# A change to a kernel

A Trainium2 kernel in raw Bass. Each change is traced through the code before it is run; then its result is given, and at the end why.

## The inputs

From the reference program:

~~~python
D_MODEL = 1024
BATCH = 1
SEQ = 256
DEPTH = 2
RET_HEADS = 4
RET_QK_DIM = 128
RET_V_DIM = 256
RET_CHUNK = 128
SB_HEADS = 8
SB_HEAD_DIM = 128
SB_BLOCK = 128
D_FF = 4 * D_MODEL
ROPE_BASE = 10000.0
NORM_EPS = 1e-6
GN_EPS = 1e-5
RET_QK = RET_HEADS * RET_QK_DIM
RET_V = RET_HEADS * RET_V_DIM
SB_W = SB_HEADS * SB_HEAD_DIM
IN_SIZES = (RET_QK, RET_QK, RET_V, RET_V, SB_W, SB_W, SB_W, D_MODEL, D_MODEL)
D_IN = RET_QK * 2 + RET_V * 2 + SB_W * 3 + D_MODEL * 2
DEPTH_2 = 1
D_MIX = D_MODEL
POOL_WINDOWS = (2, 4, 8, 16)
POOL_GROUPS = len(POOL_WINDOWS)
POOL_CH = 64
POOL_WIDTH = POOL_GROUPS * POOL_CH
MAX_WIN = max(POOL_WINDOWS)
HGRN_WIDTH = D_MIX - POOL_WIDTH
HGRN_HEAD_DIM = 128
HGRN_HEADS = HGRN_WIDTH // HGRN_HEAD_DIM
CHUNK = 64
D_FF_2 = 4 * D_MODEL
RMS_EPS = 1e-5
IN_WIDTH = POOL_WIDTH + 4 * HGRN_WIDTH
_drawn_inputs = setup_inputs
def setup_inputs(seed=0):
    out = dict(first_inputs(seed))
    for name, value in second_inputs(seed + 1).items():
        if name != "x":
            out[name + "_2"] = value
    return out
def setup_inputs(seed=0):
    import zlib
    import numpy as np
    out = dict(_drawn_inputs(seed))
    spreads = {}
    factors = {'hgrn_norm_g_2': 2.67}
    for name, (base, spread) in spreads.items():
        noise = np.random.default_rng([zlib.crc32(name.encode()), seed]).standard_normal(out[name].shape)
        drawn = base * np.exp(spread * noise) if base else spread * noise
        out[name] = __import__('jax').numpy.asarray(drawn.astype(out[name].dtype))
    for name, factor in factors.items():
        out[name] = (out[name] * factor).astype(out[name].dtype)
    return out
~~~

## The kernel

This version passes the check below. Parts that the changes do not touch are left out, as marked.

~~~python
import math
from contextlib import ExitStack
import numpy as np
import concourse.bass as bass
from concourse import mybir
F32 = mybir.dt.float32
F32R = mybir.dt.float32r
U32 = mybir.dt.uint32
U8 = mybir.dt.uint8
ALU = mybir.AluOpType
ACT = mybir.ActivationFunctionType
P = 128
D = 1024
T = 256
TILES = T // P
KT = D // P
DEPTH = 2
HALF = 512
RET_H, SB_H, HG_H = 4, 8, 6
CAUSAL = T + P
SB_SCALE = P ** -0.5
CHUNK = 64
LEVELS = (64, 32, 16, 8, 4, 2, 1)
WINDOWS = (2, 4, 8, 16)
PAD = 16
GATE_FLOOR = -40.0
NEVER = -1e9
NORM_EPS, RMS_EPS, GN_EPS = 1e-6, 1e-5, 1e-5
SLOTS = 4
AHEAD = 3
MIX_PIECES, MLP_PIECES, MIX2_PIECES = 44, 32, 17
LAYER_PIECES = MIX_PIECES + MLP_PIECES
FF_PAIRS = MLP_PIECES // 2
MIX_USES, MLP_USES, MIX2_USES = 36, FF_PAIRS, 13
LAYER_USES = MIX_USES + MLP_USES
ALL_PIECES = DEPTH * LAYER_PIECES + MIX2_PIECES + MLP_PIECES
class Place:
    def __init__(self, fixed, *terms):
        self.fixed = fixed + sum(reg * stride for reg, stride in terms if isinstance(reg, int))
        self.terms = tuple(t for t in terms if not isinstance(t[0], int))
    def __add__(self, n):
        return Place(self.fixed + n, *self.terms)
    def slot(self, n):
        assert all(stride % n == 0 for _, stride in self.terms)
        return self.fixed % n
    def count(self, more=0, per=1):
        v = self.fixed // per + more
        for reg, stride in self.terms:
            v = reg * (stride // per) + v
        return v
def constants():
    f = np.float32
    half = P // 2
# ... lines 54 to 63 left out
    before = (s < t).astype(f)
# ... lines 65 to 82 left out
def build(nc, x, w_in, p_ret, p_sb, w_out, w_up, w_down, g_mix, g_mlp, g_final, norm_mix_g_2, w_in_2, pool_w_2,
# ... lines 84 to 86 left out
    with ctx:
        SLAB = 206 * 1024
        slab = ctx.enter_context(nc.sbuf_tensor("slab", [P, SLAB], U8))
        base = slab_base(nc, SLAB)
        at = [0]
        def place(name, shape, dtype, offset=None):
            size = int(np.prod(shape[1:])) * mybir.dt.size(dtype)
            if offset is None:
                offset = at[0]
                at[0] += -(-size // 32) * 32
            assert offset + size <= SLAB, (name, offset + size - SLAB)
            return nc.alloc_sbuf_tensor_at(name, shape, dtype, offset=base + offset)
        PIECE = 2048
        HALVES = slice(0, PIECE // 2), slice(PIECE // 2, PIECE)
# ... lines 101 to 104 left out
        xs = place("xs", [P, TILES, D], F32)
        hT = place("hT", [P, KT, 2 * T], F32R)
        gain = place("gain", [P, 2, D], F32)
        htok_at = at[0]
        htok = place("htok", [P, TILES, D], F32)
# ... lines 110 to 112 left out
        wide_scale = place("wide_scale", [P, 2], F32)
# ... lines 114 to 117 left out
        rstd = place("rstd", [P, 2], F32)
# ... lines 119 to 163 left out
        wide = place("wide", [P, TILES, D], F32, squares_at)
# ... lines 165 to 185 left out
        LB_LOGIT, LB_EXP, LB, ONE_LESS, HNORM, PSCALE, LB_INV, LB_P = range(8)
        ps = ctx.enter_context(nc.psum_tensor("ps", [P, 8, HALF], F32))
        def sem(name):
            return ctx.enter_context(nc.semaphore(name))
        raw_in = [sem(f"raw_in{i}") for i in range(SLOTS)]
        hi_ready = sem("hi_ready")
        lo_ready = sem("lo_ready")
        piece_used = sem("piece_used")
        pair_act = sem("pair_act")
        pair_free = sem("pair_free")
        consts_in, masks_in = sem("consts_in"), sem("masks_in")
        x_in = [sem("x_in0"), sem("x_in1")]
        ident_in = sem("ident_in")
        gain_in = [sem("gain_in0"), sem("gain_in1")]
        small_set = sem("small_set")
        x_ready = sem("x_ready")
        sq_ready = sem("sq_ready")
        wide_ready, wide_sq_ready, wide_step = (sem(n) for n in ("wide_ready", "wide_sq_ready", "wide_step"))
        mean_ready = sem("mean_ready")
        rstd_ready = sem("rstd_ready")
        h_ready = sem("h_ready")
        h_hi, h_lo, row_sq, row_mean, row_ready = (sem(n) for n in ("h_hi", "h_lo", "row_sq", "row_mean", "row_ready"))
        h_turned = sem("h_turned")
        out_full = sem("out_full")
        down_full = sem("down_full")
# ... lines 211 to 217 left out
        ret_scores, ret_decayed, ret_out, ret_copied, ret_mean, ret_centred, ret_squared, ret_var = (
            sem(n) for n in ("ret_scores", "ret_decayed", "ret_out", "ret_copied", "ret_mean", "ret_centred",
                             "ret_squared", "ret_var"))
# ... lines 221 to 242 left out
        out_sent = sem("out_sent")
        block = ctx.enter_context(nc.Block())
        MIXER = [(name, i) for name, n in (("sbv", 4), ("sbq", 4), ("sbk", 4), ("rq", 2), ("rk", 2),
# ... lines 246 to 250 left out
        def mixer_piece(k):
            return MIXER[k]
        def mixer_use(k):
            return sum(1 for name, i in MIXER[:k] if name not in ("sbv", "rv") or i % 2)
        def use_of(name, i, L):
            return Place(mixer_use(MIXER.index((name, i))), (L, LAYER_USES))
        BY_TILE = [(0, 0), (0, 1), (1, 0), (1, 1)]
        def token_bank(t, c):
            return 4 + 2 * t + c
        GATES = {"rg": 0, "ga": 4, "gb": 8}
        def stages(k):
            todo = []
            for name, at_piece in (("sb_after", 9), ("sb_out", 11), ("sb_rest", 8), ("sb_logs", 7), ("sb_scores", 6)):
                for p in range(SB_H // 2):
                    if k == at_piece + 3 * p:
                        todo.append((name, p))
            if k in (18, 19):
                todo.append(("rotate", k - 18))
            for name, at_piece in (("ret_var", 27), ("ret_mean", 25), ("ret_out", 23), ("ret_scores", 21)):
                for h in range(RET_H):
                    if k == at_piece + 2 * h:
                        todo.append((name, h))
            return todo
        def mixer2_piece(k):
            for name, n in (("f", 3), ("q", 3), ("pool", 1), ("v", 3), ("g", 3), ("wout", 4)):
                if k < n:
                    return name, k
                k -= n
        PAIRS = [("diag", 0), ("diag", 1)] + [("level", n) for n in range(len(LEVELS))] + [("cross", 0)]
        UNITS = len(LEVELS) + 1
        UNIT_SLOT = 13
        OUT_SLOT = UNIT_SLOT + UNITS
        FIRST_UNITS, LAST_UNITS = UNIT_SLOT // 2, OUT_SLOT // 2 - 1
        def units_beside(k):
            return [s - UNIT_SLOT for s in (2 * k + 1, 2 * k + 2) if 0 <= s - UNIT_SLOT < UNITS]
        def gated_beside(k):
            return {11: (0,), 12: (1, 2)}.get(k, ())
        def firsts(u):
            return u + 1 if u < len(LEVELS) - 1 else u
        @block.sync
        def _(sp):
            def piece_in(piece, source):
                sp.wait_ge(piece_used, piece.count(1))
                s = piece.slot(SLOTS)
                d = raw[:, s, :].rearrange("p (k c) -> p k c", k=source.shape[1])
                sp.dma_start(d, source).then_inc(raw_in[s], 16)
            def gain_load(n, source, read=None):
                sp.wait_ge(*(read or (h_ready, n.count(1) * 4)))
                sp.dma_start(gain[:, n.slot(2), :], source.partition_broadcast(P)).then_inc(gain_in[n.slot(2)], 16)
            def across(w, column):
                return w.rearrange("(k p) c -> p k c", p=P)[:, :, column:column + 256]
            def along(w, row, column):
                return w.rearrange("(k p) c -> p k c", p=P)[:, row:row + 4, column:column + HALF]
            def mlp_loads(piece, up, down, beside=None):
                ups = up.rearrange("(k p) (i c) -> i p k c", p=P, c=256)
                downs = down.rearrange("(i k p) c -> i p k c", p=P, k=2)
# ... lines 307 to 319 left out
            def x_load(t):
                sp.dma_start(xs[:, t, :], xt[t]).then_inc(x_in[t], 16)
            x_load(0)
            gain_load(Place(0), g_mix[0])
            sp.dma_start(sq_c[:, 0, :], square[:, 0]).then_inc(ident_in, 16)
            for L in range(DEPTH):
                for k in range(MIX_PIECES):
# ... lines 327 to 341 left out
                    if k == 3 and L == 0:
                        sp.dma_start(sq_c[:, 1:5, :], square[:, 1:5]).then_inc(masks_in, 16)
                        sp.dma_start(mask_c[:, :], mask).then_inc(masks_in, 16)
                    if k == 5:
                        gain_load(Place(2 * L + 1), g_mlp[L])
                    if k == 6:
                        gain_load(Place(2 * L + 2), (g_mix[1], g_final)[L])
                    if k == 8 and L == 0:
                        sp.dma_start(rope_c[:, :, :], rope).then_inc(consts_in, 16)
                        sp.dma_start(decay_c[:, :, :], decay).then_inc(consts_in, 16)
                    if k == 12 and L == 1:
                        sp.dma_start(levels_c[:, :, :], levels).then_inc(cols_in, 16)
                        for row, part, n in ((LB_LOGIT, hgrn_lb_logits_2, HG_H), (HNORM, hgrn_norm_g_2, HG_H),
                                             (PSCALE, pool_scale_2, 2)):
                            sp.dma_start(hcol[:, row, 0:n], part[0].rearrange("(h p) -> p h", p=P),
                                         allow_slow_non_contiguous=True).then_inc(cols_in, 16)
                    if k == 16 and L == 1:
                        sp.wait_ge(pool_w_zero, 1)
                        for g in range(len(WINDOWS)):
                            lo = 64 * (g % 2)
                            sp.dma_start(pool_w[lo:lo + 64, g // 2, lo:lo + 64], pool_w_2[0, g]).then_inc(pool_w_in, 16)
                mlp_loads(Place(MIX_PIECES, (L, LAYER_PIECES)), w_up[L], w_down[L],
                          (lambda: gain_load(Place(5), norm_mix_g_2[0])) if L else None)
            first = DEPTH * LAYER_PIECES
            for k in range(MIX2_PIECES):
# ... lines 367 to 372 left out
                    gain_load(Place(6), norm_mlp_g_2[0], (x_ready, 4 * 6))
                if k == 3:
                    sp.wait_ge(x_ready, 4 * 6)
                    sp.dma_start(restart_c[:, :], restart).then_inc(consts2_in, 16)
                    sp.dma_start(counts_c[:, :, :], counts).then_inc(consts2_in, 16)
            mlp_loads(Place(first + MIX2_PIECES), w_up_2[0], w_down_2[0])
            gain_load(Place(7), final_norm_g_2, (h_ready, 8 + 4 * 5))
            ot = out.rearrange("b (n p) d -> (b n) p d", p=P)
            for t in range(TILES):
                sp.wait_ge(h_ready, 8 + 4 * 6 + 2 * (t + 1))
                sp.dma_start(ot[t], htok[:, t, :]).then_inc(out_sent, 16)
            sp.wait_ge(out_sent, 16 * TILES)
        @block.tensor
        def _(pe):
            def mm(o, lhsT, rhs, start, stop):
                return pe.matmul(o, lhsT, rhs, start=start, stop=stop)
            def split_ready(piece):
                pe.wait_ge(lo_ready, piece.count(1))
                s = piece.slot(SLOTS)
                return w_hi[:, s, :], w_lo[:, s, :]
            def across(piece, use, moving, between=None):
                hi, lo = split_ready(piece)
                pe.wait_ge(pair_free, use.count(1))
                for m in range(2):
                    bank = ps[:, 2 * use.slot(2) + m, :]
                    for k in range(KT):
                        c = k * 256 + m * P
                        mm(bank, hi[:, c:c + P], moving[:, k, :], k == 0, False)
                        last = mm(bank[:, T:2 * T], lo[:, c:c + P], moving[:, k, 0:T], False, k == KT - 1)
                    if m == 0 and between:
                        between()
                last.then_inc(piece_used, 1)
            def three(o, stationary, t, hi, lo, start, stop):
                a, b = stationary[:, t * P:(t + 1) * P], stationary[:, T + t * P:T + (t + 1) * P]
                mm(o, a, hi, start, False)
                mm(o, a, lo, False, False)
                return mm(o, b, hi, False, stop)
            def turn_tile(n, t, c):
                pe.wait_ge(h_ready, n.count(0) * 4 + (8 + 2 * t + c + 1))
                for k in range(4):
                    last = pe.transpose(ps[:, token_bank(t, c), k * P:(k + 1) * P],
                                        htok[:, t, c * HALF + k * P:c * HALF + (k + 1) * P], ident)
                last.then_inc(h_turned, 1)
            def hi_products(piece, use, t):
                pe.wait_ge(hi_ready, piece.count(1) * 2)
                if t == 0:
                    pe.wait_ge(pair_free, use.count(1))
                tokens = slice(t * P, (t + 1) * P)
                for m in range(2):
                    bank = ps[:, 2 * use.slot(2) + m, :].rearrange("p (s t) -> p s t", s=2)
                    for k in range(KT):
                        both = hT[:, k, :].rearrange("p (s t) -> p s t", s=2)
                        mm(bank[:, :, tokens], w_hi[:, piece.slot(SLOTS), k * 256 + m * P:k * 256 + (m + 1) * P],
                           both[:, :, tokens], t == 0 and k == 0, False)
            def lo_products(piece, use):
                pe.wait_ge(lo_ready, piece.count(1))
                for m in range(2):
                    bank = ps[:, 2 * use.slot(2) + m, T:2 * T]
                    for k in range(KT):
                        last = mm(bank, w_lo[:, piece.slot(SLOTS), k * 256 + m * P:k * 256 + (m + 1) * P],
                                  hT[:, k, 0:T], False, k == KT - 1)
                last.then_inc(piece_used, 1)
            def across_by_token(n, piece, use, between):
                turned_at = n.count(0) * 4
                pe.wait_ge(h_lo, turned_at + 2)
                hi_products(piece, use, 0)
                between()
                hi_products(piece + 1, use + 1, 0)
                pe.wait_ge(h_lo, turned_at + 4)
                for j in range(2):
                    hi_products(piece + j, use + j, 1)
                    lo_products(piece + j, use + j)
            def down_products(piece, slot, t, c, first, last_one):
                hi, lo = split_ready(piece)
                for k in range(2):
                    w = slice(k * D + c * HALF, k * D + (c + 1) * HALF)
                    last = three(ps[:, 4 + 2 * t + c, :], uT[:, slot, k, :], t, hi[:, w], lo[:, w],
                                 first and k == 0, last_one and k == 1)
                return last
            def down(piece, i, first, slot):
                pe.wait_ge(u_lo, i.count(1))
                for t, c in BY_TILE:
                    last = down_products(piece, slot, t, c, first, False)
                last.then_inc(piece_used, 1)
            def mlp(n, stage, piece, use):
                turn_tile(n, 1, 0)
                across_by_token(n, piece, use, lambda: turn_tile(n, 1, 1))
                down(piece + 2, Place(0, *stage), True, 0)
                with pe.Fori(0, (FF_PAIRS - 4) // 2) as i:
                    here = Place(piece.fixed + 3, *piece.terms, (i, 4))
                    up = Place(use.fixed + 2, *use.terms, (i, 2))
                    for j in range(2):
                        across(here + 2 * j, up + j, hT)
                        down(here + (2 * j + 1), Place(1 + j, *stage, (i, 2)), False, (1 + j) % 2)
                across(piece + 27, use + 14, hT)
                across(piece + 28, use + 15, hT)
                down(piece + 29, Place(13, *stage), False, 1)
                pe.wait_ge(u_lo, Place(15, *stage).count(1))
                for t in range(TILES):
                    for c in range(2):
                        last = down_products(piece + 30, 0, t, c, False, False)
                    if t == 1:
                        last.then_inc(piece_used, 1)
                    for c in range(2):
                        last = down_products(piece + 31, 2, t, c, False, True)
                        if (t, c) != BY_TILE[-1]:
                            last.then_inc(down_full, 1)
                last.then_inc(piece_used, 1)
            def out_products(piece, i, t, moving):
                hi, lo = split_ready(piece)
                for k in range(4):
                    w = slice(k * HALF, (k + 1) * HALF)
                    last = three(ps[:, 4 + 2 * t + i % 2, :], moving[:, 4 * (i // 2) + k, :], t, hi[:, w], lo[:, w],
                                 i < 2 and k == 0, i >= 2 and k == 3)
                return last
            def out_piece(piece, i, moving=hT):
                for t in range(TILES):
                    last = out_products(piece, i, t, moving)
                last.then_inc(piece_used, 1)
            def out_by_token(n, piece, moving=hT):
                out_products(piece, 2, 0, moving).then_inc(out_full, 1)
                out_products(piece + 1, 3, 0, moving).then_inc(out_full, 1)
                turn_tile(n, 0, 0)
                out_products(piece, 2, 1, moving).then_inc(piece_used, 1)
                turn_tile(n, 0, 1)
                out_products(piece + 1, 3, 1, moving).then_inc(piece_used, 1)
            def causal(bank, lhs0, lhs1, rhs):
                mm(bank[:, 0:T], lhs0, rhs, True, True)
                return mm(bank[:, T:CAUSAL], lhs1, rhs[:, P:T], True, True)
            pe.wait_ge(ident_in, 16)
            for L in range(DEPTH):
# ... lines 504 to 506 left out
                def stage(name, i):
# ... lines 508 to 566 left out
                    elif name == "ret_var":
                        pe.wait_ge(ret_summed, head.count(1) * 2)
                        mm(ps[:, 7, 0:T], mean_w, rsq[:, 0, :], True, True).then_inc(ret_var, 1)
                for k in range(MIX_PIECES):
                    kind, i = mixer_piece(k)
                    piece = Place(k, (L, LAYER_PIECES))
                    use = Place(mixer_use(k), (L, LAYER_USES))
                    if kind in ("sbv", "rv"):
                        def products(j, t, half):
                            hi, lo = split_ready(piece + j)
                            row = i % 2 + j
                            for kk in (2 * half, 2 * half + 1):
                                w = slice(kk * HALF, (kk + 1) * HALF)
                                last = three(ps[:, 2 * use.slot(2) + t, :], hT[:, 4 * row + kk, :], t, hi[:, w], lo[:, w],
                                             row == 0 and kk == 0, row == 1 and kk == 3)
                            return last
# ... lines 583 to 613 left out
                    else:
                        if kind == "pret":
                            pe.wait_ge(ret_lo, Place(RET_H - 1, (L, RET_H)).count(1))
                        if kind == "psb":
                            pe.wait_ge(sb_lo, Place(3, (L, 4)).count(1))
                        across(piece, use, {"pret": retT, "psb": sbT}.get(kind, hT))
                    for s in stages(k):
                        stage(*s)
                mlp(Place(1, (L, 2)), ((L, FF_PAIRS),), Place(MIX_PIECES, (L, LAYER_PIECES)),
                    Place(MIX_USES, (L, LAYER_USES)))
            first, use0 = DEPTH * LAYER_PIECES, DEPTH * LAYER_USES
            turn_tile(Place(4), 0, 0)
            turn_tile(Place(4), 0, 1)
            def turn_other():
                turn_tile(Place(4), 1, 0)
                turn_tile(Place(4), 1, 1)
            across_by_token(Place(4), Place(first), Place(use0), turn_other)
            def pairs(n):
                kind, i = PAIRS[n]
                if n >= 2:
                    pe.wait_ge(pairs_placed, n - 1)
                o = ps[:, 4 + 2 * (n % 2):6 + 2 * (n % 2), :].rearrange("p b c -> p (b c)")
                if kind == "diag":
                    for j in range(6):
                        h, t = divmod(6 * i + j, 2)
                        c = slice(t * P, (t + 1) * P)
                        last = mm(o[:, j * P:(j + 1) * P], hk[:, h, c], hq[:, h, c], True, True)
                elif kind == "level":
                    m = LEVELS[i]
                    if m > 1:
                        pe.wait_ge(x_first, firsts(i))
                    pe.wait_ge(x_second, i + 1)
                    for j in range(HG_H * TILES):
                        tokens = slice((j % 2) * P, (j % 2 + 1) * P)
                        side = (hz, hlog)[i % 2][:, j // 2, tokens]
                        rhs = side.rearrange("p (b two m) -> p b two m", two=2, m=m)[:, :, 1, :]
                        last = mm(o[:, j * CHUNK:(j + 1) * CHUNK].rearrange("p (b m) -> p b m", m=m),
                                  side if m > 1 else hk[:, j // 2, tokens], rhs, True, True)
                else:
                    pe.wait_ge(x_first, firsts(len(LEVELS)))
                    pe.wait_ge(x_second, len(LEVELS) + 1)
                    side = (hz, hlog)[len(LEVELS) % 2]
                    for h in range(HG_H):
                        last = mm(o[:, h * P:(h + 1) * P], side[:, h, 0:P], side[:, h, P:T], True, True)
                last.then_inc(pairs_full, 1)
            def slot(n):
                if n == UNIT_SLOT:
                    pe.wait_ge(f_k, 3)
                    pe.wait_ge(silu_done, 3)
                    pairs(0)
                    pairs(1)
                if 0 <= n - UNIT_SLOT < UNITS:
                    pairs(2 + n - UNIT_SLOT)
                if n == OUT_SLOT:
                    pe.wait_ge(pairs_placed, len(PAIRS))
                    for r in range(3):
                        for j in range(2):
                            h = 2 * r + j
                            o, c = ps[:, 4 + r, j * T:(j + 1) * T], slice(h * P, (h + 1) * P)
                            mm(o[:, 0:P], hv[:, 0, c], st[:, 2 * h, :], True, True)
                            mm(o[:, P:T], hv[:, 0, c], cross[:, h, :], True, False)
                            last = mm(o[:, P:T], hv[:, 1, c], st[:, 2 * h + 1, :], False, True)
                        last.then_inc(o_full, 1)
                if n == OUT_SLOT + 1:
                    pe.wait_ge(pool_step, 9)
                    pe.wait_ge(pool_w_in, 16 * len(WINDOWS))
                    for b in range(2):
                        last = mm(ps[:, 7, b * T:(b + 1) * T], pool_w[:, b, :], pmix[:, b, :], True, True)
                    last.then_inc(pool_full, 1)
                    for r in range(3):
                        pe.wait_ge(o_copied, r + 1)
                        pe.wait_ge(o_squared, r + 1)
                        mm(ps[:, 4 + r, :], mean_w, hb[:, 2 * r:2 * r + 2, :], True, True).then_inc(o_mean, 1)
# ... lines 687 to 712 left out
        def _(act):
            def convert(piece):
                s = piece.slot(SLOTS)
                act.wait_ge(raw_in[s], piece.count(1, SLOTS) * 16)
                for half in HALVES:
                    act.activation(w_hi[:, s, half], raw[:, s, half], ACT.Copy).then_inc(hi_ready, 1)
            def carry_cross(piece, use):
                act.wait_ge(piece_used, piece.count(SLOTS + 1))
                b = 2 * use.slot(2)
                act.activation(carry[:, use.slot(2), :, :], ps[:, b:b + 2, T:2 * T], ACT.Copy).then_inc(pair_act, 1)
            def square_sum(n, t, c):
                act.wait_ge(x_ready, n.count(0) * 4 + (2 * t + c + 1))
                half = slice(c * HALF, (c + 1) * HALF)
                act.activation(htok[:, t, half], xs[:, t, half], ACT.Square, scale=D ** -0.5,
                               accum_out=sumsq[:, 2 * t + c:2 * t + c + 1]).then_inc(sq_ready, 1)
            def turned_hi(h, t, c):
                act.wait_ge(h_turned, h.count(0) * 4 + (2 * t + c + 1))
                act.activation(hT[:, 4 * c:4 * c + 4, t * P:(t + 1) * P],
                               ps[:, token_bank(t, c), :].rearrange("p (k c) -> p k c", c=P),
                               ACT.Copy).then_inc(h_hi, 1)
            def mlp(n, h, stage, piece, use, more):
                for t, c in BY_TILE:
                    turned_hi(h, t, c)
                convert(piece + 2)
                for t in range(TILES):
                    act.wait_ge(x_ready, n.count(1) * 4)
                    act.activation(squares[:, :], xs[:, t, :], ACT.Square, scale=D ** -0.5,
                                   accum_out=row_sumsq[:, t:t + 1]).then_inc(row_sq, 1)
                    if t == 0:
                        act.wait_ge(row_sq, stage.count(0) * 2 + 1)
                carry_cross(piece, use)
                convert(piece + 3)
                carry_cross(piece + 1, use + 1)
                convert(piece + 4)
                convert(piece + 5)
                with act.Fori(0, (FF_PAIRS - 4) // 2) as i:
                    here, u = Place(piece.fixed + 3, *piece.terms, (i, 4)), Place(use.fixed + 2, *use.terms, (i, 2))
                    for j in range(2):
                        carry_cross(here + 2 * j, u + j)
                        convert(here + (2 * j + 3))
                        convert(here + (2 * j + 4))
                carry_cross(piece + 27, use + 14)
                convert(piece + 30)
                convert(piece + 31)
                carry_cross(piece + 28, use + 15)
                if more:
                    convert(piece + 32)
# ... lines 760 to 841 left out
            def wide_square(t, c):
                q = slice(c * HALF, (c + 1) * HALF)
                act.wait_ge(wide_ready, 2 * t + c + 1)
                act.activation(wide_sq[:, t, q], wide[:, t, q], ACT.Square, scale=D ** -0.5,
                               accum_out=wide_sums[:, 2 * t + c:2 * t + c + 1]).then_inc(wide_sq_ready, 1)
# ... lines 847 to 858 left out
            for t in range(TILES):
                act.wait_ge(rstd_ready, 2 * 2 + (t + 1))
                act.activation(xs[:, t, :], wide[:, t, :], ACT.Copy, scale=rstd[:, t:t + 1]).then_inc(x_ready, 2)
            act.wait_ge(lb_step, 1)
            act.activation(hcol[:, LB_EXP, :], hcol[:, LB_EXP, :], ACT.Exp).then_inc(lb_step, 1)
# ... lines 864 to 943 left out
                for r in gated_beside(k):
                    act.wait_ge(o_gated, r + 1)
                    act.activation(yT[:, 2 + 2 * r:4 + 2 * r, 0:T], ho[:, 2 * r:2 * r + 2, :],
                                   ACT.Copy).then_inc(o_hi, 1)
            mlp(Place(6), Place(5), Place(2), Place(first + MIX2_PIECES), Place(use0 + MIX2_USES), False)
            for t, c in BY_TILE:
                square_sum(Place(7), t, c)
        @block.gpsimd
        def _(pool):
            def scales(m, eps):
                for t in range(TILES):
                    c = slice(t, t + 1)
                    pool.wait_ge(sq_ready, m.count(0) * 4 + 2 * (t + 1))
                    pool.tensor_scalar(meansq[:, c], sumsq[:, 2 * t:2 * t + 1], sumsq[:, 2 * t + 1:2 * t + 2], eps,
                                       ALU.add, ALU.add).then_inc(mean_ready, 1)
                    pool.wait_ge(mean_ready, m.count(0) * 2 + (t + 1))
                    pool.tensor_tensor(rstd[:, c], meansq[:, c], powers[:, 0:1], ALU.pow).then_inc(rstd_ready, 1)
            def mlp(stage, eps):
                for t in range(TILES):
                    c = slice(t, t + 1)
                    pool.wait_ge(row_sq, stage.count(0) * 2 + (t + 1))
                    pool.tensor_tensor(row_sumsq[:, c], row_sumsq[:, c], eps, ALU.add).then_inc(row_mean, 1)
                    pool.wait_ge(row_mean, stage.count(0) * 2 + (t + 1))
                    pool.tensor_tensor(row_scale[:, c], row_sumsq[:, c], powers[:, 1:2], ALU.pow).then_inc(row_ready, 1)
            pool.memset(pool_w[:, :, :], 0.0).then_inc(pool_w_zero, 1)
            pool.memset(powers[:, 0:1], -0.5).then_inc(small_set, 1)
            pool.memset(powers[:, 1:2], -1.0).then_inc(small_set, 1)
            pool.memset(rms_eps[:, :], RMS_EPS).then_inc(small_set, 1)
            pool.memset(gn_eps[:, :], GN_EPS).then_inc(small_set, 1)
            pool.memset(norm_eps[:, 0:1], NORM_EPS).then_inc(small_set, 1)
            pool.memset(norm_eps[:, 1:2], RMS_EPS).then_inc(small_set, 1)
            pool.wait_ge(small_set, 6)
            pool.sem_inc(piece_used, SLOTS)
            pool.sem_inc(pair_free, 2)
            pool.sem_inc(h_ready, 8)
            for t in range(TILES):
                pool.wait_ge(x_in[t], 16)
                pool.sem_inc(x_ready, 2)
            for L in range(DEPTH):
                scales(Place(L), NORM_EPS)
                for k in range(MIX_PIECES):
                    kind, i = mixer_piece(k)
                    if kind == "rg":
                        pool.wait_ge(gate_sig, Place(GATES[kind] + i, (L, 12)).count(1))
                        g = gr[:, 2 * i:2 * i + 2, :]
                        pool.tensor_tensor(g, g, gtmp[:, :, :], ALU.mult).then_inc(gate_done, 1)
                    for name, i in stages(k):
                        pair = Place(i, (L, SB_H // 2))
                        if name == "ret_out":
# ... lines 993 to 998 left out
                        elif name == "ret_mean":
                            pool.wait_ge(ret_squared, Place(i, (L, RET_H)).count(1))
                            pool.tensor_tensor(rsq[:, 0, :], rsq[:, 0, :], rsq[:, 1, :], ALU.add).then_inc(ret_summed, 1)
                        elif name == "rotate":
# ... lines 1003 to 1008 left out
            for t in range(TILES):
                c = slice(t, t + 1)
                pool.wait_ge(sq_ready, 8 + 2 * (t + 1))
                pool.tensor_scalar(meansq[:, c], sumsq[:, 2 * t:2 * t + 1], sumsq[:, 2 * t + 1:2 * t + 2], NORM_EPS,
                                   ALU.add, ALU.add).then_inc(mean_ready, 1)
                pool.wait_ge(mean_ready, 4 + (t + 1))
                pool.tensor_scalar(row_bias[:, c], meansq[:, c], RMS_EPS, None, ALU.mult).then_inc(wide_step, 1)
                pool.wait_ge(wide_sq_ready, 2 * (t + 1))
                pool.wait_ge(wide_step, 3 * t + 1)
                pool.tensor_scalar(wide_scale[:, c], wide_sums[:, 2 * t:2 * t + 1], wide_sums[:, 2 * t + 1:2 * t + 2],
                                   row_bias[:, c], ALU.add, ALU.add).then_inc(wide_step, 1)
                pool.wait_ge(wide_step, 3 * t + 2)
                pool.tensor_tensor(wide_scale[:, c], wide_scale[:, c], powers[:, 0:1], ALU.pow).then_inc(wide_step, 1)
                pool.tensor_tensor(rstd[:, c], meansq[:, c], powers[:, 0:1], ALU.pow).then_inc(rstd_ready, 1)
            pool.memset(pads[:, :, :, 0:PAD], 0.0).then_inc(pads_zero, 1)
            lbs = [hcol[:, r, :] for r in (LB_LOGIT, LB_EXP, LB, ONE_LESS)]
# ... lines 1025 to 1033 left out
            def first_gaps(n):
                if n >= 2:
                    pool.wait_ge(pairs_full, n + 1)
                else:
                    pool.wait_ge(f_cum, 3)
                    pool.wait_ge(f_k, 3)
                m = LEVELS[n]
                v = (hz, hlog)[n % 2][:, :, :].rearrange("p h (b two m) -> p (h b) two m", two=2, m=m)
                b = hb[:, :, :].rearrange("p h (b two m) -> p (h b) two m", two=2, m=m)
                end = b[:, :, 0, m - 1:m].to_broadcast([P, HG_H * T // (2 * m), m])
                pool.tensor_tensor(v[:, :, 0, :], end, b[:, :, 0, :], ALU.subtract).then_inc(e_first, 1)
            def sides_beside(u):
                if u + 1 < UNITS and u + 1 != len(LEVELS) - 1:
                    first_side(u + 1)
                if u + 2 < len(LEVELS) - 1:
                    first_gaps(u + 2)
                elif u + 2 == len(LEVELS):
                    pool.wait_ge(pairs_full, u + 3)
                    side = (hz, hlog)[len(LEVELS) % 2]
                    pool.tensor_tensor(side[:, :, CHUNK:P], hb[:, :, P - 1:P].to_broadcast([P, HG_H, CHUNK]),
                                       hb[:, :, CHUNK:P], ALU.subtract).then_inc(e_first, 1)
            def first_side(n):
                m = LEVELS[n] if n < len(LEVELS) else P
                pool.wait_ge(e_exp, n + 1)
                v = (hz, hlog)[n % 2][:, :, :].rearrange("p h (b two m) -> p (h b) two m", two=2, m=m)[:, :, 0, :]
                kk = hk[:, :, :].rearrange("p h (b two m) -> p (h b) two m", two=2, m=m)[:, :, 0, :]
                pool.tensor_tensor(v, v, kk, ALU.mult).then_inc(x_first, 1)
# ... lines 1061 to 1094 left out
        def _(dve):
            def convert(piece):
                s = piece.slot(SLOTS)
                for n, half in enumerate(HALVES):
                    dve.wait_ge(hi_ready, piece.count(0) * 2 + (n + 1))
                    last = dve.tensor_tensor(w_lo[:, s, half], raw[:, s, half], w_hi[:, s, half].bitcast(F32),
                                             ALU.subtract)
                last.then_inc(lo_ready, 1)
            def split_lo(o, hi, value):
                return dve.tensor_tensor(o, value, hi.bitcast(F32), ALU.subtract)
            def add_cross(use, o):
                dve.wait_ge(pair_act, use.count(1))
                b = 2 * use.slot(2)
                dve.tensor_tensor(o, ps[:, b:b + 2, 0:T], carry[:, use.slot(2), :, :], ALU.add).then_inc(pair_free, 1)
            def quarter(t, c):
                return slice(c * HALF, (c + 1) * HALF)
            def norm_rows(n, m, t):
                dve.wait_ge(rstd_ready, m.count(0) * 2 + (t + 1))
                dve.wait_ge(gain_in[n.slot(2)], n.count(1, 2) * 16)
                for c in range(2):
                    q = quarter(t, c)
                    dve.scalar_tensor_tensor(out=htok[:, t, q], in0=xs[:, t, q], scalar=rstd[:, t:t + 1],
                                             in1=gain[:, n.slot(2), q], op0=ALU.mult, op1=ALU.mult).then_inc(h_ready, 1)
            def turned_lo(h, t, c):
                dve.wait_ge(h_hi, h.count(0) * 4 + (2 * t + c + 1))
                split_lo(hT[:, 4 * c:4 * c + 4, T + t * P:T + (t + 1) * P], hT[:, 4 * c:4 * c + 4, t * P:(t + 1) * P],
                         ps[:, token_bank(t, c), :].rearrange("p (k c) -> p k c", c=P)).then_inc(h_lo, 1)
            def down_sum(n, h, stage, piece, t, c):
                q = quarter(t, c)
                if t == 0 and c == 0:
                    dve.wait_ge(row_ready, stage.count(1) * 2)
                if (t, c) == (1, 1):
                    dve.wait_ge(piece_used, (piece + 31).count(SLOTS + 1))
                else:
                    dve.wait_ge(down_full, h.count(0, 2) * 3 + (2 * t + c + 1))
                dve.scalar_tensor_tensor(out=xs[:, t, q], in0=ps[:, 4 + 2 * t + c, :], scalar=row_scale[:, t:t + 1],
                                         in1=xs[:, t, q], op0=ALU.mult, op1=ALU.add).then_inc(x_ready, 1)
            def mlp(n, h, stage, piece, use, more):
                def out_row(t, c):
                    q = quarter(t, c)
                    if t == 0:
                        dve.wait_ge(out_full, h.count(0, 2) * 2 + (c + 1))
                    else:
                        dve.wait_ge(piece_used, (piece + (c - 2)).count(SLOTS + 1))
                    dve.tensor_tensor(xs[:, t, q], ps[:, 4 + 2 * t + c, :], xs[:, t, q], ALU.add).then_inc(x_ready, 1)
                    dve.wait_ge(x_ready, n.count(0) * 4 + (2 * t + c + 1))
                    dve.wait_ge(gain_in[n.slot(2)], n.count(1, 2) * 16)
                    dve.tensor_tensor(htok[:, t, q], xs[:, t, q], gain[:, n.slot(2), q], ALU.mult).then_inc(h_ready, 1)
                out_row(0, 0)
                out_row(0, 1)
                turned_lo(h, 0, 0)
                out_row(1, 0)
                turned_lo(h, 0, 1)
                out_row(1, 1)
                turned_lo(h, 1, 0)
                turned_lo(h, 1, 1)
                convert(piece + 1)
                convert(piece + 2)
                def up(piece, use, i, slot, before=True, ahead=True):
                    if before:
                        dve.wait_ge(u_lo, i.count(0))
                    dve.wait_ge(pair_act, use.count(1))
                    b = 2 * use.slot(2)
                    dve.tensor_tensor(us[:, :, :], ps[:, b:b + 2, 0:T], carry[:, use.slot(2), :, :],
                                      ALU.add).then_inc(pair_free, 1)
                    dve.wait_ge(pair_free, use.count(3))
                    dve.scalar_tensor_tensor(out=usq[:, :, :], in0=us[:, :, :], scalar=0.0, in1=us[:, :, :],
                                             op0=ALU.max, op1=ALU.mult).then_inc(u_squared, 1)
                    if ahead:
                        convert(piece + 3)
                    dve.wait_ge(u_squared, i.count(1))
                    dve.tensor_copy(uT[:, slot, :, 0:T], usq[:, :, :]).then_inc(u_hi, 1)
                    dve.wait_ge(u_hi, i.count(1))
                    split_lo(uT[:, slot, :, T:2 * T], uT[:, slot, :, 0:T], usq[:, :, :]).then_inc(u_lo, 1)
                count = lambda i, *more: Place(i, *((reg, stride * FF_PAIRS) for reg, stride in stage.terms), *more) \
                    + stage.fixed * FF_PAIRS
                up(piece, use, count(0), 0, before=False)
                up(piece + 1, use + 1, count(1), 1)
                convert(piece + 5)
                with dve.Fori(0, (FF_PAIRS - 4) // 2) as i:
                    here, u = Place(piece.fixed + 3, *piece.terms, (i, 4)), Place(use.fixed + 2, *use.terms, (i, 2))
                    for j in range(2):
                        up(here + 2 * j, u + j, count(2 + j, (i, 2)), j)
                        convert(here + (2 * j + 4))
                up(piece + 27, use + 14, count(14), 0)
                convert(piece + 31)
                up(piece + 28, use + 15, count(15), 2, ahead=False)
                if more:
                    convert(piece + 32)
            for L in range(DEPTH):
# ... lines 1185 to 1205 left out
                def stage(name, i):
# ... lines 1207 to 1235 left out
                    elif name == "rotate":
# ... lines 1237 to 1241 left out
                        dve.tensor_tensor(tmp, ps[:, 4:6, :].rearrange("p b (h t) -> p (b h) t", h=2),
                                          rope_c[:, 1:2, :].to_broadcast([P, RET_H, T]), ALU.mult).then_inc(rope_sin, 1)
                        dve.wait_ge(rope_cos, part.count(1))
                        dve.wait_ge(rope_sin, part.count(1))
# ... lines 1246 to 1264 left out
                for k in range(MIX_PIECES):
# ... lines 1266 to 1268 left out
                    if kind in ("sbv", "rv"):
                        if i % 2 == 1:
                            dve.wait_ge(pair_act, use.count(1))
                            b = ps[:, 2 * use.slot(2) + 1, :]
                            if kind == "sbv":
                                dve.tensor_copy(sbv[:, 1, HALF * (i // 2):HALF * (i // 2 + 1)], b).then_inc(pair_free, 1)
                            else:
                                dve.tensor_copy(retqkv[:, 2 * (i // 2):2 * (i // 2) + 2, 3, :],
# ... lines 1277 to 1312 left out
                    if gate is not None:
# ... lines 1314 to 1318 left out
                        if kind == "rg" and i or kind == "ga" and i == 0:
                            dve.wait_ge(gate_done, Place(i if kind == "rg" else RET_H, (L, RET_H)).count(0))
                        dve.tensor_scalar(gtmp[:, :, :], g, GATE_FLOOR, None, ALU.max).then_inc(gate_clamped, 1)
                    if k < MIX_PIECES - 2:
                        convert(piece + AHEAD)
# ... lines 1324 to 1333 left out
                    Place(MIX_USES, (L, LAYER_USES)), True)
            first, use0 = DEPTH * LAYER_PIECES, DEPTH * LAYER_USES
            dve.wait_ge(gain_in[0], 3 * 16)
            def wide_sum(t, c):
                q = quarter(t, c)
                down_sum(Place(3), Place(3), Place(1), Place(first - MLP_PIECES), t, c)
                dve.wait_ge(x_ready, 4 * 4 + (2 * t + c + 1))
                dve.tensor_tensor(wide[:, t, q], xs[:, t, q], gain[:, 0, q], ALU.mult).then_inc(wide_ready, 1)
            def wide_rows(t):
                dve.wait_ge(wide_step, 3 * (t + 1))
                dve.wait_ge(gain_in[1], 3 * 16)
                for c in range(2):
                    q = quarter(t, c)
                    dve.scalar_tensor_tensor(out=htok[:, t, q], in0=wide[:, t, q], scalar=wide_scale[:, t:t + 1],
                                             in1=gain[:, 1, q], op0=ALU.mult, op1=ALU.mult).then_inc(h_ready, 1)
            wide_sum(0, 0)
            wide_sum(0, 1)
            wide_rows(0)
            wide_sum(1, 0)
            turned_lo(Place(4), 0, 0)
            turned_lo(Place(4), 0, 1)
            wide_sum(1, 1)
            wide_rows(1)
            turned_lo(Place(4), 1, 0)
# ... lines 1358 to 1382 left out
            def second_side(n):
                m = LEVELS[n] if n < len(LEVELS) else P
                dve.wait_ge(e_exp, n + 1)
                if n == 0:
                    dve.wait_ge(silu_done, 3)
                v = (hz, hlog)[n % 2][:, :, :].rearrange("p h (b two m) -> p (h b) two m", two=2, m=m)[:, :, 1, :]
                q = hq[:, :, :].rearrange("p h (b two m) -> p (h b) two m", two=2, m=m)[:, :, 1, :]
                dve.tensor_tensor(v, v, q, ALU.mult).then_inc(x_second, 1)
# ... lines 1391 to 1407 left out
            def take(u):
                if u + 1 < UNITS:
                    second_side(u + 1)
                if u < len(LEVELS):
                    put(2 + u)
# ... lines 1413 to 1528 left out
def slab_base(nc, size):
    return nc.sbuf_base - size
_INS = ["x", "w_in", "p_ret", "p_sb", "w_out", "w_up", "w_down", "g_mix", "g_mlp", "g_final", "norm_mix_g_2", "w_in_2",
        "pool_w_2", "pool_scale_2", "hgrn_lb_logits_2", "hgrn_norm_g_2", "w_out_2", "norm_mlp_g_2", "w_up_2",
        "w_down_2", "final_norm_g_2"]
def kernel(**inputs):
    import concourse.bacc as _bacc
    from concourse.bass_utils import run_bass_kernel_spmd as _run
    nc = _bacc.Bacc("TRN2", target_bir_lowering=False, num_devices=1)
    arrays, args = {}, []
    for name, a in [(n, np.ascontiguousarray(inputs[n])) for n in _INS] + list(constants().items()):
        arrays[f"in_{name}_dram"] = a
        args.append(nc.dram_tensor(f"in_{name}_dram", a.shape, mybir.dt.from_np(a.dtype), kind="ExternalInput").ap())
    args.append(nc.dram_tensor("out_0_dram", (1, T, D), F32, kind="ExternalOutput").ap())
    build(nc, *args)
    return _run(nc, [arrays], core_ids=[0]).results[0]["out_0_dram"]
~~~

## The check

Each version is built for the chip and then run in the instruction-level simulator with its race detector on. The run must end, and the outputs must be finite and agree with the reference within bounds. A version can fail by a data race, a semaphore race, a deadlock, NaN or inf, wrong values, a read of memory that it has not written, or a refusal by the build. The simulator fills memory that was never written with NaN and refuses most reads of bytes that still belong to an earlier tile. The race detector takes semaphore waits and drains, with what follows from them, as order. Queue order serves between TensorE's matmuls and transposes, except in the row-tile case below; on another engine it does not order a compute instruction's write after an earlier compute instruction's read, whatever the distance. It also counts as data races, when nothing orders them, two engines on one PSUM bank and 32-partition quadrant, reads included; two matmuls from different row tiles of one tiling mode into one bank and quadrant; and two Pool instructions in which different Q7 cores both read or both write the same 16 partitions, the cores being counted from each operand's start partition. A wait on an engine's compute instruction covers its earlier compute instructions. Most reads of SBUF or PSUM bytes last written under another tensor's name are refused, padding included.

## Change 1, to the kernel above

~~~diff
--- before.py
+++ after.py
@@ -198,7 +198,7 @@
         ident_in = sem("ident_in")
         gain_in = [sem("gain_in0"), sem("gain_in1")]
         small_set = sem("small_set")
-        x_ready = sem("x_ready")
+        x_ready, row_gained = sem("x_ready"), sem("row_gained")
         sq_ready = sem("sq_ready")
         wide_ready, wide_sq_ready, wide_step = (sem(n) for n in ("wide_ready", "wide_sq_ready", "wide_step"))
         mean_ready = sem("mean_ready")
@@ -268,7 +268,7 @@
                 todo.append(("rotate", k - 18))
             for name, at_piece in (("ret_var", 27), ("ret_mean", 25), ("ret_out", 23), ("ret_scores", 21)):
                 for h in range(RET_H):
-                    if k == at_piece + 2 * h:
+                    if k == at_piece + 2 * h + (name == "ret_var" and h == RET_H - 1):
                         todo.append((name, h))
             return todo
         def mixer2_piece(k):
@@ -379,9 +379,11 @@
             gain_load(Place(7), final_norm_g_2, (h_ready, 8 + 4 * 5))
             ot = out.rearrange("b (n p) d -> (b n) p d", p=P)
             for t in range(TILES):
-                sp.wait_ge(h_ready, 8 + 4 * 6 + 2 * (t + 1))
-                sp.dma_start(ot[t], htok[:, t, :]).then_inc(out_sent, 16)
-            sp.wait_ge(out_sent, 16 * TILES)
+                for c in range(2):
+                    half = slice(c * HALF, (c + 1) * HALF)
+                    sp.wait_ge(h_ready, 8 + 4 * 6 + 2 * t + c + 1)
+                    sp.dma_start(ot[t][:, half], htok[:, t, half]).then_inc(out_sent, 16)
+            sp.wait_ge(out_sent, 16 * 2 * TILES)
         @block.tensor
         def _(pe):
             def mm(o, lhsT, rhs, start, stop):
@@ -432,12 +434,13 @@
                         last = mm(bank, w_lo[:, piece.slot(SLOTS), k * 256 + m * P:k * 256 + (m + 1) * P],
                                   hT[:, k, 0:T], False, k == KT - 1)
                 last.then_inc(piece_used, 1)
-            def across_by_token(n, piece, use, between):
+            def across_by_token(n, piece, use, between, after):
                 turned_at = n.count(0) * 4
                 pe.wait_ge(h_lo, turned_at + 2)
                 hi_products(piece, use, 0)
                 between()
                 hi_products(piece + 1, use + 1, 0)
+                after()
                 pe.wait_ge(h_lo, turned_at + 4)
                 for j in range(2):
                     hi_products(piece + j, use + j, 1)
@@ -456,7 +459,7 @@
                 last.then_inc(piece_used, 1)
             def mlp(n, stage, piece, use):
                 turn_tile(n, 1, 0)
-                across_by_token(n, piece, use, lambda: turn_tile(n, 1, 1))
+                across_by_token(n, piece, use, lambda: turn_tile(n, 1, 1), lambda: None)
                 down(piece + 2, Place(0, *stage), True, 0)
                 with pe.Fori(0, (FF_PAIRS - 4) // 2) as i:
                     here = Place(piece.fixed + 3, *piece.terms, (i, 4))
@@ -627,7 +630,7 @@
             def turn_other():
                 turn_tile(Place(4), 1, 0)
                 turn_tile(Place(4), 1, 1)
-            across_by_token(Place(4), Place(first), Place(use0), turn_other)
+            across_by_token(Place(4), Place(first), Place(use0), lambda: None, turn_other)
             def pairs(n):
                 kind, i = PAIRS[n]
                 if n >= 2:
@@ -950,9 +953,12 @@
                 square_sum(Place(7), t, c)
         @block.gpsimd
         def _(pool):
-            def scales(m, eps):
+            def scales(m, eps, arriving=False):
                 for t in range(TILES):
                     c = slice(t, t + 1)
+                    if arriving:
+                        pool.wait_ge(x_in[t], 16)
+                        pool.sem_inc(x_ready, 2)
                     pool.wait_ge(sq_ready, m.count(0) * 4 + 2 * (t + 1))
                     pool.tensor_scalar(meansq[:, c], sumsq[:, 2 * t:2 * t + 1], sumsq[:, 2 * t + 1:2 * t + 2], eps,
                                        ALU.add, ALU.add).then_inc(mean_ready, 1)
@@ -976,11 +982,8 @@
             pool.sem_inc(piece_used, SLOTS)
             pool.sem_inc(pair_free, 2)
             pool.sem_inc(h_ready, 8)
-            for t in range(TILES):
-                pool.wait_ge(x_in[t], 16)
-                pool.sem_inc(x_ready, 2)
             for L in range(DEPTH):
-                scales(Place(L), NORM_EPS)
+                scales(Place(L), NORM_EPS, arriving=not L)
                 for k in range(MIX_PIECES):
                     kind, i = mixer_piece(k)
                     if kind == "rg":
@@ -1109,12 +1112,14 @@
             def quarter(t, c):
                 return slice(c * HALF, (c + 1) * HALF)
             def norm_rows(n, m, t):
+                dve.wait_ge(sq_ready, m.count(0) * 4 + 2 * (t + 1))
+                dve.wait_ge(gain_in[n.slot(2)], n.count(1, 2) * 16)
+                dve.tensor_tensor(htok[:, t, :], xs[:, t, :], gain[:, n.slot(2), :], ALU.mult).then_inc(row_gained, 1)
+                dve.wait_ge(row_gained, m.count(0) * 2 + (t + 1))
                 dve.wait_ge(rstd_ready, m.count(0) * 2 + (t + 1))
-                dve.wait_ge(gain_in[n.slot(2)], n.count(1, 2) * 16)
                 for c in range(2):
                     q = quarter(t, c)
-                    dve.scalar_tensor_tensor(out=htok[:, t, q], in0=xs[:, t, q], scalar=rstd[:, t:t + 1],
-                                             in1=gain[:, n.slot(2), q], op0=ALU.mult, op1=ALU.mult).then_inc(h_ready, 1)
+                    dve.tensor_scalar(htok[:, t, q], htok[:, t, q], rstd[:, t:t + 1], None, ALU.mult).then_inc(h_ready, 1)
             def turned_lo(h, t, c):
                 dve.wait_ge(h_hi, h.count(0) * 4 + (2 * t + c + 1))
                 split_lo(hT[:, 4 * c:4 * c + 4, T + t * P:T + (t + 1) * P], hT[:, 4 * c:4 * c + 4, t * P:(t + 1) * P],
@@ -1168,7 +1173,8 @@
                     split_lo(uT[:, slot, :, T:2 * T], uT[:, slot, :, 0:T], usq[:, :, :]).then_inc(u_lo, 1)
                 count = lambda i, *more: Place(i, *((reg, stride * FF_PAIRS) for reg, stride in stage.terms), *more) \
                     + stage.fixed * FF_PAIRS
-                up(piece, use, count(0), 0, before=False)
+                up(piece, use, count(0), 0, before=False, ahead=False)
+                convert(piece + 3)
                 up(piece + 1, use + 1, count(1), 1)
                 convert(piece + 5)
                 with dve.Fori(0, (FF_PAIRS - 4) // 2) as i:
@@ -1340,12 +1346,15 @@
                 dve.wait_ge(x_ready, 4 * 4 + (2 * t + c + 1))
                 dve.tensor_tensor(wide[:, t, q], xs[:, t, q], gain[:, 0, q], ALU.mult).then_inc(wide_ready, 1)
             def wide_rows(t):
+                dve.wait_ge(sq_ready, 8 + 2 * (t + 1))
+                dve.wait_ge(gain_in[1], 3 * 16)
+                dve.tensor_tensor(htok[:, t, :], wide[:, t, :], gain[:, 1, :], ALU.mult).then_inc(row_gained, 1)
+                dve.wait_ge(row_gained, 4 + (t + 1))
                 dve.wait_ge(wide_step, 3 * (t + 1))
-                dve.wait_ge(gain_in[1], 3 * 16)
                 for c in range(2):
                     q = quarter(t, c)
-                    dve.scalar_tensor_tensor(out=htok[:, t, q], in0=wide[:, t, q], scalar=wide_scale[:, t:t + 1],
-                                             in1=gain[:, 1, q], op0=ALU.mult, op1=ALU.mult).then_inc(h_ready, 1)
+                    dve.tensor_scalar(htok[:, t, q], htok[:, t, q], wide_scale[:, t:t + 1], None,
+                                      ALU.mult).then_inc(h_ready, 1)
             wide_sum(0, 0)
             wide_sum(0, 1)
             wide_rows(0)
~~~

### Trace

1. The hunks in diff order.
 - New semaphore `row_gained`.
 - `stages`: `ret_var` for h=3 moves from k=33 to k=34.
 - SP output: four half-row DMAs from `htok`, with `out_sent` expected at 64.
 - `across_by_token` gains `after`. For `Place(4)` both tile 1 transposes move behind `hi_products(piece + 1, use + 1, 0)`.
 - `scales(..., arriving)`: the x_in waits and `x_ready` increments move inside the t loop.
 - `norm_rows`: one full-row xs*gain into `htok`, then two in-place `tensor_scalar` by `rstd`.
 - `mlp` on DVE: the first `up` runs without its convert, and `convert(piece + 3)` follows it.
 - `wide_rows`: full-row wide*gain into `htok`, then in-place scaling by `wide_scale`.

2. `stages(k)`. For h=0,1,2, `ret_var` stays at 27, 29, 31; h=3 is at 34. All engines take the k from this one function. The consumer is `pe.wait_ge(ret_lo, Place(RET_H - 1, (L, RET_H)).count(1))` at `pret`, which precedes `stages(k)` of its piece, so `pret` must start after 34. The printed start of MIXER fills pieces 0 to 15. The other kinds (rv, rg, ga, gb, pret, psb, wout) have 28 pieces, four each by their 1024 columns, so they start at 16, 20, ..., 40. The old code needed `pret` after 33, hence at 36 or later. The new k=34 is still in front of it. The list itself is left out, but this arithmetic closes the cycle. Bank 7 is next needed by the token banks of wout at 40, with `pret` and its `ret_lo` wait between if it comes at 36.

3. Output DMAs. The base is 8+4*6=32. The waits are 33, 34, 35, 36, one for each `h_ready` increment of (t,c) = (0,0), (0,1), (1,0), (1,1). Each DMA reads exactly the half just finished. `out_sent` receives 4*16=64 and only the total is waited for. The halves written to `out` are disjoint. Closed.

4. `arriving`. Pool increments `x_ready` to 2 after x_in[0], then waits `sq_ready` >= 2. ACT's `square_sum` for (0,0) and (0,1) asks for `x_ready` 1 and 2, so it proceeds. Then t=1: x_in[1], `x_ready` 4, `sq_ready` 4. Could ACT read tile 1 before it arrives? It asks for 3, reachable only after the second increment. No cycle and no early read.

5. `norm_rows`. For m=0 the `sq_ready` waits are 2 and 4; for m=1, 6 and 8. `square_sum` uses `htok` as its discarded output, so the full-row write needs both halves finished, and `m*4+2*(t+1)` gives that. xs is covered too, because those ACT instructions waited on `x_ready`. `row_gained`: 1,2 for L=0, 3,4 for L=1, 5,6 for the wide rows, 7,8 for the final norm, if its left-out call uses m=3, which the matching `sq_ready` count of 12 requires. DVE alone increments it. The in-place scaling waits for it, closing the read after write. `tensor_scalar` with a [P,1] fp32 scalar in SBUF is legal. The gain slot may be reloaded only after an `h_ready` count reached by the later scaling, so the earlier gain read is covered.

6. `mlp` on DVE. `up(piece, ...)` ends with `u_lo`; then piece+3 is converted. PE needs `lo_ready` for piece+3 only after `down(piece + 2)`, which needs this `u_lo`. ACT's `convert(piece + 3)` follows `carry_cross(piece, use)` and waits on nothing later on DVE. The conversion order stays +3, +4, +5, so `lo_ready` counts keep their meaning. Closed.

7. `across_by_token` for `Place(4)`. PE now waits `hi_ready` for first+1 before transposing tile 1. Could ACT convert first+1 only after `turned_hi` of tile 1? That would be a cycle. ACT's mlp with `more` converts piece+32 = first; the conversion of first+1 stands in left-out lines 847 to 858, so this cannot be settled. `pair_free` for use0+1 needs mlp pair 15 summed, which precedes `wide_sum` on DVE. The transposes still wait for `h_ready`, so banks 6 and 7 have been read by then.

8. `wide_rows`. The new read is `dve.tensor_tensor(htok[:, t, :], wide[:, t, :], gain[:, 1, :], ALU.mult)`. Who wrote `wide[:, 0, HALF:]`? The DVE instruction just before it, in `wide_sum(0, 1)`: `dve.tensor_tensor(wide[:, t, q], ...).then_inc(wide_ready, 1)`, making `wide_ready` 2. Is its completion waited for?
 The old code waited `wide_step` >= 3, which Pool reaches after `wide_sq_ready` >= 2, which ACT reaches after `wide_ready` >= 2. That chain proved the write. The new read stands above the `wide_step` wait.

9. The waits now in front: `sq_ready` >= 10, and `gain_in[1]` >= 48. The gain load waits for `h_ready` 24, reached in the layer 1 mlp, long before `wide`. `sq_ready` 10 comes from `square_sum(..., 0, 1)`, which waits for `x_ready` 18, incremented by `down_sum`. That increment precedes the write of `wide`, whose own issue waits on the same `x_ready` 18. So `square_sum` itself proves nothing about `wide_ready` 2.
 Only an ACT order with `wide_square(0, 1)` in front of `square_sum(..., 0, 1)` would prove it. That order is in the left-out lines. The printed data flow favours the opposite: `x_ready` arrives before `wide_ready`, and Pool consumes `sq_ready` first and `wide_sq_ready` after.

10. Does the DVE queue close it? "VectorE: DVE Perf Modes" in the Trainium skill says the pipeline drain does not make a same-engine read after write safe, and reports stale tails of a tile just written. The kernel likewise waits before each such read: `x_ready` before `wide`, `row_gained` before the scaling. Here the two instructions are adjacent in effect, with only waits between. For t=1 the same holds: `sq_ready` 12 rests on `x_ready` 20, while `wide[:, 1, HALF:]` needs `wide_ready` 4.

11. Other accesses there. `htok` after `square_sum` is covered by `sq_ready`. The later ACT rewrite of xs from `wide` only reads `wide`. The in-place scaling waits for `row_gained` 5 or 6 and `wide_step`.

12. Weighing. The steps close the output, arrival, norm and mlp hunks. Two places hang on left-out ACT lines. The transposes' move would deadlock only under an unfavourable conversion place. The `wide` read is unordered unless ACT squares `wide` before xs, and the printed waits name no `wide_ready`. The forecast is a data race on `wide` between `wide_sum(0, 1)` and the first product of `wide_rows(0)`, with real doubt because of the unseen order.

Verdict before the run: it fails with a data race (chance of passing: 37 in 100).

### Result

The version failed with a data race.

~~~text
RaceCondition: Single-core race (core 0)
READ(wide_100) without proper synchronization with prior op WRITE(wide_100) which is DVE instruction #759, but this READ is only synchronized with DVE instructions through #758.
Prior Instruction I-8868 : DVE TensorTensor wait:S[x_ready]>=18 out=[dt.float32@wide_100_set+512:[[2048, 128], [1, 512]]] in=[dt.float32@xs_52_set+512:[[2048, 128], [1, 512]], dt.float32@gain_54_set+512:[[2048, 128], [1, 512]]] op=AluOpType.mult  update:S[wide_ready]++1
Current Instruction I-8871 : DVE TensorTensor wait:S[gain_in1]>=48 out=[dt.float32@htok_55_set:[[2048, 128], [1, 1024]]] in=[dt.float32@wide_100_set:[[2048, 128], [1, 1024]], dt.float32@gain_54_set+1024:[[2048, 128], [1, 1024]]] op=AluOpType.mult  update:S[row_gained]++1
~~~

## Trying a fix

Steps 8 and 9 found it: I-8868, `wait:S[x_ready]>=18`, is the `wide` write of `wide_sum(0, 1)`, DVE #759, raising `wide_ready` to 2. I-8871 reads both halves, ordered only through #758. It needs `wide_ready` 2, and tile 1 needs 4; `sq_ready` must stay for `htok`.

~~~diff
--- before.py
+++ after.py
@@ -1348,4 +1348,5 @@
             def wide_rows(t):
                 dve.wait_ge(sq_ready, 8 + 2 * (t + 1))
+                dve.wait_ge(wide_ready, 2 * (t + 1))
                 dve.wait_ge(gain_in[1], 3 * 16)
                 dve.tensor_tensor(htok[:, t, :], wide[:, t, :], gain[:, 1, :], ALU.mult).then_inc(row_gained, 1)
~~~

DVE raises `wide_ready` twice per tile before `wide_rows(t)`, so counts 2 and 4 are reached without another engine, cover both halves and add no cycle. Later increments follow the wait in DVE order. Two risks rest on left-out lines: where ACT converts piece first+1, which decides whether the moved transposes deadlock, and whether `wide_sq` shares bytes with `htok`, now written before `wide_step`. A pass is more likely than not. Chance of passing: 77 in 100.

The patched version passed the check.

The pass confirms the cure, which was not run on a chip: both halves of `wide` are waited for in both tiles. It adds no needless order and keeps the product above the `wide_step` wait, giving up only its start before the second half of `wide` is complete. The forecast's two risks, which rest on left-out lines, did not show. The pass covers the hunks together and proves none alone.

## Why change 1 failed

The rule that decides the case is that queue order on DVE does not make a write visible to a later read. It comes from the check and from "VectorE: DVE Perf Modes" of the Trainium skill.

Before the change, `dve.wait_ge(wide_step, 3 * (t + 1))` protected the read: that count rests on Pool's `wide_sq_ready` wait, and so on ACT's `wide_ready` wait.

On a chip the outcome is unclear: the page measured stale tails between adjacent instructions, but this read reaches column 512 only after 512 earlier columns, so stale data is unlikely and not excluded.

The trace in hindsight. Steps 8 to 10 decided it, and they hold. The first run settles step 9's doubt: the ACT order in the left-out lines does not cover the product. Step 7's doubt about the conversion of first+1 is settled by the patched version, which passed with the moved transposes. Step 2's place for `pret` was inferred from a list left out; that pass is consistent with it.

To carry over. When one fused DVE operation is split and its first half is moved above a wait, list every input which that wait had proved written, including tiles written by DVE itself, and every earlier access to the output which it had proved finished. Find for each a remaining wait or drain that proves it, most simply a wait on the semaphore of the earlier instruction.
